# A change to a kernel

A Trainium2 kernel in Tile. Each change is traced through the code before it is run; then its result is given, and at the end why.

## The inputs

From the reference program:

~~~python
D_MODEL = 1024
BATCH = 1
SEQ = 256
DEPTH = 1
D_MIX = 2 * D_MODEL
D_SSD = D_MIX // 2
D_SC = D_MIX - D_SSD
SSD_HEADDIM = 64
SSD_HEADS = D_SSD // SSD_HEADDIM
SSD_GROUPS = 4
SSD_HPG = SSD_HEADS // SSD_GROUPS
SSD_STATE = 128
SSD_CONV = 4
D_XBC = D_SSD + 2 * SSD_GROUPS * SSD_STATE
CHUNK = 128
SC_GROUPS = 16
SC_CONV = 3
N_META = 16
META_PAD = CHUNK - N_META
IN_COLS = D_SSD + D_XBC + SSD_HEADS + 3 * D_SC
N_EXPERT_GROUPS = 4
EXPERTS_PER_GROUP = 4
N_EXPERTS = N_EXPERT_GROUPS * EXPERTS_PER_GROUP
TOP_K = 2
D_EXPERT = 512
EPS = 1e-6
kernel_name = "hymba_ssd_shortconv_hier_moe_block"
_drawn_inputs = setup_inputs
def setup_inputs(seed: int = 0) -> dict:
    key = jax.random.key(seed)
    ks = jax.random.split(key, 24)
    f32 = jnp.float32
    nrm = lambda k, shp, s: (jax.random.normal(k, shp, f32) * s)
    dt0 = jnp.exp(jax.random.uniform(ks[6], (DEPTH, SSD_HEADS), f32, np.log(1e-3), np.log(1e-1)))
    return {
        "x": jax.random.normal(ks[0], (BATCH, SEQ, D_MODEL), f32),
        "meta_tokens": nrm(ks[1], (N_META, D_MODEL), 1.0),
        "norm_mix": 1.0 + nrm(ks[2], (DEPTH, D_MODEL), 0.02),
        "w_in": nrm(ks[3], (DEPTH, D_MODEL, IN_COLS), D_MODEL ** -0.5),
        "ssd_conv_w": nrm(ks[4], (DEPTH, SSD_CONV, D_XBC), SSD_CONV ** -0.5),
        "ssd_conv_b": nrm(ks[5], (DEPTH, D_XBC), 0.02),
        "dt_bias": dt0 + jnp.log(-jnp.expm1(-dt0)),
        "A_log": jnp.log(jax.random.uniform(ks[7], (DEPTH, SSD_HEADS), f32, 1.0, 16.0)),
        "D_skip": 1.0 + nrm(ks[8], (DEPTH, SSD_HEADS), 0.1),
        "ssd_norm": 1.0 + nrm(ks[9], (DEPTH, D_SSD), 0.02),
        "sc_conv_w": nrm(ks[10], (DEPTH, SC_CONV, D_SC), SC_CONV ** -0.5),
        "sc_norm": 1.0 + nrm(ks[11], (DEPTH, D_SC), 0.02),
        "w_out": nrm(ks[12], (DEPTH, D_MIX, D_MODEL), D_MIX ** -0.5),
        "norm_ffn": 1.0 + nrm(ks[13], (DEPTH, D_MODEL), 0.02),
        "router_group_w": nrm(ks[14], (DEPTH, D_MODEL, N_EXPERT_GROUPS), D_MODEL ** -0.5),
        "router_group_b": nrm(ks[15], (DEPTH, N_EXPERT_GROUPS), 0.01),
        "router_expert_w": nrm(ks[16], (DEPTH, D_MODEL, N_EXPERTS), D_MODEL ** -0.5),
        "router_expert_b": nrm(ks[17], (DEPTH, N_EXPERTS), 0.01),
        "expert_w_gate": nrm(ks[18], (DEPTH, N_EXPERTS, D_MODEL, D_EXPERT), D_MODEL ** -0.5),
        "expert_w_up": nrm(ks[19], (DEPTH, N_EXPERTS, D_MODEL, D_EXPERT), D_MODEL ** -0.5),
        "expert_w_down": nrm(ks[20], (DEPTH, N_EXPERTS, D_EXPERT, D_MODEL), D_EXPERT ** -0.5),
        "norm_final": 1.0 + nrm(ks[21], (D_MODEL,), 0.02),
    }
def setup_inputs(seed=0):
    import zlib
    import numpy as np
    out = dict(_drawn_inputs(seed))
    spreads = {}
    factors = {'ssd_conv_b': 2.734,
     'ssd_norm': 2.791,
     'sc_norm': 4.348,
     'norm_ffn': 3.066,
     'router_group_b': 64.0,
     'router_expert_b': 6.744,
     'norm_final': 7.586}
    for name, (base, spread) in spreads.items():
        noise = np.random.default_rng([zlib.crc32(name.encode()), seed]).standard_normal(out[name].shape)
        drawn = base * np.exp(spread * noise) if base else spread * noise
        out[name] = __import__('jax').numpy.asarray(drawn.astype(out[name].dtype))
    for name, factor in factors.items():
        out[name] = (out[name] * factor).astype(out[name].dtype)
    return out
~~~

## The kernel

This version passes the check below. Parts that the changes do not touch are left out, as marked.

~~~python
import concourse.bass as bass
import concourse.tile as tile
from concourse import mybir
from concourse._compat import with_exitstack
from contextlib import ExitStack, nullcontext
F32 = mybir.dt.float32
F32R = mybir.dt.float32r
BF = mybir.dt.bfloat16
I32 = mybir.dt.int32
AF = mybir.ActivationFunctionType
OP = mybir.AluOpType
AX = mybir.AxisListType
PSUM = bass.MemoryType.PSUM
DRAM = bass.MemoryType.DRAM
L, NM, S, D = 272, 16, 256, 1024
KT = 8
# ... lines 17 to 22 stand in the diff
def raw(ap, offset, dims):
    return bass.AP(tensor=ap.tensor, offset=ap.offset + offset, ap=dims)
@with_exitstack
def body(ctx, tc, x, meta_tokens, norm_mix, w_in, ssd_conv_w, ssd_conv_b, dt_bias, A_log, D_skip,
         ssd_norm, sc_conv_w, sc_norm, w_out, norm_ffn, router_group_w, router_group_b,
# ... lines 28 to 30 left out
    V, A, G, T = nc.vector, nc.scalar, nc.gpsimd, nc.tensor
    ctx.enter_context(tc.manual_schedule())
    cp = ctx.enter_context(tc.tile_pool(name="consts", bufs=1))
    ps = ctx.enter_context(tc.tile_pool(name="psum", bufs=2, space=PSUM))
    dr = ctx.enter_context(tc.tile_pool(name="dram", bufs=1, space=DRAM))
    ring = ctx.enter_context(tc.tile_pool(name="ring", bufs=RING))
    def dump(name, ap):
        if dbg is not None and name in dbg:
            nc.sync.dma_start(dbg[name], ap)
    def slot(name, pool=None):
        return (pool or ring).tile([128, 2048], F32, name=name, tag="S")
    def bank(tag, name):
        return ps.tile([128, 512], F32, name=name, tag=tag, bufs=2)
    acc = [[ps.tile([128, 512], F32, name="acc%d%d" % (b, n), bufs=1) for n in range(2)] for b in range(2)]
    CH = [("B", 2048), ("C", 2560), ("xs0", 1024), ("xs1", 1536), ("z0", 0), ("z1", 512),
          ("c0", 4112), ("h0", 5136), ("b0", 3088), ("c1", 4624), ("h1", 5648), ("b1", 3600)]
    NIN = 2 * len(CH)
    NW = NIN + 8
    stream, home = {}, {}
    nload = [0, 0]
    between = []
    def load(n, pool=None):
        for j in range(nload[0], min(nload[0] + n, NW + 96)):
            nload[0] += 1
            if pool is None:
# ... lines 56 to 58 left out
            if j < NIN:
                w = w.rearrange("p (k c) -> p k c", k=KT)
                q = 2 if j == 0 else 1
                for i in range(q):
                    nc.sync.dma_start(w[:, :, i * (256 // q):(i + 1) * (256 // q)],
                                      raw(w_in, CH[j // 2][1] + 256 * (j % 2) + i * (256 // q),
                                          [[6160, 128], [128 * 6160, KT], [1, 256 // q]]))
                    for a in between[:3]:
                        nc.sync.dma_start(*a)
                    del between[:3]
            elif j < NW:
                w = w.rearrange("p (k c) -> p k c", k=2)
                nc.sync.dma_start(w, raw(w_out, (j - NIN) * 256 * D, [[D, 128], [128 * D, 2], [1, D]]))
            else:
                pair, r = divmod(j - NW, 12)
# ... lines 74 to 81 stand in the diff
    idt = cp.tile([128, 128], F32, name="idt")
    eps = cp.tile([128, 1], F32, name="eps")
    sl = cp.tile([128, CAP], F32, name="sl")
    gf = cp.tile([128, KT], F32, name="gf")
    rk = cp.tile([128, 2, NE], F32, name="rk")
    comb = cp.tile([128, 2, NE], F32, name="comb")
    fcol = cp.tile([128, KT], F32, name="fcol")
# ... lines 89 to 92 left out
    up = eu.enter_context(tc.tile_pool(name="upool", bufs=1, side="right"))
    es = ExitStack()
    bp = es.enter_context(tc.tile_pool(name="bconsts", bufs=1))
    wk = es.enter_context(tc.tile_pool(name="bwork", bufs=2))
    def small(name, cols=L):
        return wk.tile([128, L], F32, name=name, tag="s", bufs=3)[:, :cols]
    v = {}
    xt = slot("xt").rearrange("p (b d) -> p b d", b=2)
    sA = slot("sA")
    gmix = sA[:, 0:1024]
    mt, gmt, mu, blocks = (sA[:, 1024 + 128 * i:1152 + 128 * i] for i in range(4))
    ends = sA[:, 1536:1552]
    st = slot("sB")
    pr, jp, half, half2 = (st[:, 128 * i:128 * i + 128] for i in range(4))
    selr = st[:, 512:768].rearrange("p (a c) -> p a c", a=2)
    wdt = st[:, 768:896].rearrange("p (k c) -> p k c", k=KT)
    sC = slot("sC")
    Bt = sC[:, 0:1088].rearrange("p (g t) -> p g t", g=4)
    mask = sC[:, 1088:1488]
    upper, nupper, below = (sC[:, 1488 + 128 * i:1616 + 128 * i] for i in range(3))
    zero = sC[:, 1968:1969]
    wer = st[:, 896:1024].rearrange("p (k c) -> p k c", k=KT)
    wgr = sC[:, 1872:1904].rearrange("p (k c) -> p k c", k=KT)
    nc.sync.dma_start(mt, raw(meta_tokens, 0, [[128, 128], [1, 128]]))
    for b in range(2):
        for n in range(2):
            nc.sync.dma_start(xt[:, b, 512 * n:512 * n + 512], raw(x, 128 * D * b + 512 * n, [[D, 128], [1, 512]]))
        if b == 0:
# ... lines 121 to 127 stand in the diff
    norms = bp.tile([128, 8], F32, name="norms")
    row = lambda p, n: raw(p, 0, [[128, n], [1, 128]])
# ... lines 130 to 136 stand in the diff
                (wer, raw(router_expert_w, 0, [[16, 128], [2048, KT], [1, 16]])),
                (rbias[:, 0:4], raw(router_group_b, 0, [[0, 128], [1, 4]])),
                (rbias[:, 4:20], raw(router_expert_b, 0, [[0, 128], [1, 16]]))]
    load(6)
    G.iota(jp, pattern=[[1, 128]], base=0, channel_multiplier=-1, allow_small_or_imprecise_dtypes=True)
    V.memset(eps, EPS)
    V.tensor_scalar(idt, jp, 0.0, None, op0=OP.is_equal)
    warm = bp.tile([128, 1], F32, name="warm")
    A.activation(warm, eps, AF.Sqrt)
    G.iota(half[:2], pattern=[[1, 128]], base=64, channel_multiplier=-64, allow_small_or_imprecise_dtypes=True)
    G.iota(mask[:, 0:256], pattern=[[1, 256]], base=16, channel_multiplier=-1, allow_small_or_imprecise_dtypes=True)
    G.iota(mask[:, 256:400], pattern=[[1, 144]], base=0, channel_multiplier=-1, allow_small_or_imprecise_dtypes=True)
    lowm = bp.tile([128, 4, 4], F32, name="lowm")
    G.iota(lowm, pattern=[[1, 4], [-1, 4]], base=0, channel_multiplier=0, allow_small_or_imprecise_dtypes=True)
    V.memset(zero, 0.0)
    onesb = bp.tile([128, 128], BF, name="onesb")
# ... lines 153 to 155 left out
    f0 = slot("f0").bitcast(F32R)
    G.iota(sl, pattern=[[1, CAP]], base=-1024, channel_multiplier=0, allow_small_or_imprecise_dtypes=True)
    mean = bp.tile([128, 2, 32], F32, name="mean")
    V.memset(mean[:, 0], 1.0 / 256)
    V.memset(mean[:, 1], 0.0)
    V.memset(mean[0:64, 1, 0:16], 1.0 / 64)
    V.memset(mean[64:128, 1, 16:32], 1.0 / 64)
    V.tensor_scalar(upper, jp, 0.0, None, op0=OP.is_ge)
    V.tensor_scalar(nupper, jp, 0.0, -1.0, op0=OP.is_ge, op1=OP.mult)
    V.tensor_scalar(below, jp, 0.0, None, op0=OP.is_lt)
    sup = bp.tile([128, 128], BF, name="sup")
    V.tensor_scalar(sup, jp, 0.0, None, op0=OP.is_gt)
    uh = up.tile([128, KT, L], F32R, name="uh")
    ul = up.tile([128, KT, L], F32R, name="ul")
    un, rr = {}, {}
# ... lines 171 to 177 left out
        rr[b] = r = norms[:, b:b + 1]
# ... lines 179 to 186 left out
        A.activation(mu, mt, AF.Square, accum_out=norms[:, 2:3])
# ... lines 188 to 192 left out
        V.scalar_tensor_tensor(mu, mt, r, gmt, op0=OP.mult, op1=OP.mult)
# ... lines 194 to 201 left out
    def x_part(b, n, c0=0, c1=512):
        T.matmul(acc[b][n][:, c0:c1], idt, xt[:, b, 512 * n + c0:512 * n + c1], start=(c0 == 0), stop=False,
                 skip_group_check=True)
    def u_turn(b, q):
        t0 = NM + 128 * b
        p = bank(("pj", "m")[q], "up").rearrange("p (k t) -> p k t", k=4)
        for i in range(4):
            k = 4 * q + i
            T.transpose(p[:, i], un[b][:, k * 128:(k + 1) * 128], idt)
        A.activation(uh[:, 4 * q:4 * q + 4, t0:t0 + 128], p, AF.Copy)
        return p
    def u_low(b, q, p):
        t0 = NM + 128 * b
        V.tensor_tensor(ul[:, 4 * q:4 * q + 4, t0:t0 + 128], p,
                        uh[:, 4 * q:4 * q + 4, t0:t0 + 128].bitcast(F32), op=OP.subtract)
    units = [("dt", 0, 0, 0)]
    for j, (name, _) in enumerate(CH):
        t0 = {"B": 0, "C": 12, "x": 0, "z": NM, "c": 14, "h": 14, "b": NM}[name[0]]
        units += [(name, 2 * j + c // 2, c, t0) for c in range(4)]
    NU = len(units)
    units += [("o", NIN + k // 2, k, 0) for k in range(16)]
    at = {(u[0], u[2]): i for i, u in enumerate(units)}
    parts = {}
    def split_hi(i):
        if i >= len(units) or i in parts:
            return
        name, j, c, _ = units[i]
# ... lines 229 to 241 stand in the diff
            A.activation(parts[i][3], yt(c), AF.Copy)
    def split_lo(i):
        if i >= len(units):
# ... lines 245 to 252 stand in the diff
            V.tensor_tensor(yl, yt(c), yh.bitcast(F32), op=OP.subtract)
    def project(i):
# ... lines 255 to 265 stand in the diff
        for st_, mv in ((yh, wh), (yl, wh), (yh, wl)):
# ... lines 267 to 281 stand in the diff
        V.scalar_tensor_tensor(ab, at_, -1.0, at_, op0=OP.mult, op1=OP.max)
        A.activation(ee, ab, AF.Exp, scale=-1.0)
    def dt_softplus(n):
        hp = ab
        if n == 0:
            V.tensor_scalar(s2, ee, 2.0, None, op0=OP.add)
# ... lines 288 to 290 left out
            V.tensor_scalar(hp, zz, 1.0 / 17, None, op0=OP.mult)
        else:
            for c in ((15, 13, 11, 9), (7, 5, 3))[n - 1]:
                V.scalar_tensor_tensor(hp, hp, 1.0 / c, zz, op0=OP.add, op1=OP.mult)
    def dt_last():
        hp, dtt, dA = ab, v["dtt"], v["dA"]
        V.scalar_tensor_tensor(hp, hp, 1.0, s2, op0=OP.add, op1=OP.mult)
        V.tensor_scalar(at_, at_, 0.0, None, op0=OP.max)
        V.scalar_tensor_tensor(dtt.rearrange("p b h -> p (b h)"), hp, 2.0, at_, op0=OP.mult, op1=OP.add)
        V.scalar_tensor_tensor(dA, dtt, -1.0, ea[:, None, :].to_broadcast([128, 3, 16]), op0=OP.mult, op1=OP.mult)
    def dt_sums():
        dtt, dA = v["dtt"], v["dA"]
        kp = bank("m", "kp")
# ... lines 304 to 312 left out
        aT = wk.tile([128, 512], F32, name="r", tag="r")[:16, :S]
# ... lines 314 to 316 left out
        adr = dr.tile([16, S], F32, name="adr")
        nc.sync.dma_start(adr, aT)
        for a in range(2):
            v["abc", a] = slot("abc%d" % a).rearrange("p (h q) -> p h q", h=8)
            nc.sync.dma_start(v["abc", a], raw(adr, 8 * S * a, [[0, 128], [S, 8], [1, S]]))
        dump("dtt", dtt)
        dump("aT", aT)
    dcol = bp.tile([128, 8], F32, name="dcol")
    col = bp.tile([128, 128], F32, name="col")
    sel = bp.tile([128, 2, 128], F32R, name="sel")
    wr = bp.tile([128, KT, 32], F32, name="wr")
    four = bp.tile([128, 32], F32, name="four")
    cb = col[:, 0:16]
    cw = col[:, 16:80].rearrange("p (k t) -> p k t", k=4)
    scw = col[:, 80:104].rearrange("p (k t) -> p k t", k=3)
    gssd = col[:, 104:112]
    gsc = col[:, 112:120]
    gfr = col[:, 120:128]
    def columns():
        prp = bank("m", "prp")
        T.transpose(prp[:, :128], pr, idt)
        V.tensor_copy(col, prp[:, :128])
        A.activation(ea, alog, AF.Exp)
        V.tensor_scalar(mask, mask, 0.0, None, op0=OP.is_ge)
# ... lines 341 to 343 left out
        V.tensor_mul(half[:2], half[:2], half2[:2])
    def columns4():
        dkp = bank("m", "dkp")
        T.matmul(dkp[:, :8], half[:2], dsk, start=True, stop=True)
        V.tensor_copy(dcol, dkp[:, :8])
    def columns5():
        V.tensor_reduce(four, idt.rearrange("p (a c) -> p c a", a=4), axis=AX.X, op=OP.add)
        V.tensor_copy(selr[:, 0], four[:, 0:1].to_broadcast([128, 128]))
        V.tensor_copy(selr[:, 1, 0:64], four[:, 0:1].to_broadcast([128, 64]))
        V.tensor_copy(selr[:, 1, 64:128], four[:, 16:17].to_broadcast([128, 64]))
        V.tensor_copy(sel, selr)
    def columns3():
        V.tensor_tensor(wr[:, :, 0:4], wgr, gfr[:, :, None].to_broadcast([128, KT, 4]), op=OP.mult)
        V.tensor_tensor(wr[:, :, 4:20], wer, gfr[:, :, None].to_broadcast([128, KT, 16]), op=OP.mult)
        V.memset(wr[:, :, 20:32], 0.0)
        V.tensor_scalar(lowm, lowm, 0.0, 2e-38, op0=OP.is_le, op1=OP.mult)
    def xs_(t):
        return v["xs", t // 4][:, t % 4]
# ... lines 362 to 364 left out
    def cb_part(g):
        Ct, cbm = v["Ct"], v["cbm"]
        p = bank("m", "cbp")
# ... lines 368 to 372 left out
    def xdt_part(t):
        dtt = v["dtt"]
        p = bank("m", "xT").rearrange("p (b f) -> p b f", b=4)
        for b in range(2):
            T.transpose(p[:, b], xs_(t)[:, 128 * b:128 * (b + 1)], idt)
        T.transpose(p[:16, 2], xs_(t)[:, 256:272], idt)
        f = slice(128 * t, 128 * (t + 1))
        V.tensor_tensor(v["xdt"][:, 0:2, f].rearrange("p b (h d) -> p b h d", h=2),
                        p[:, 0:2].rearrange("p b (h d) -> p b h d", h=2),
                        dtt[:, 0:2, 2 * t:2 * t + 2][:, :, :, None].to_broadcast([128, 2, 2, 64]), op=OP.mult)
# ... lines 383 to 390 left out
        V.tensor_scalar(seg2, seg2, 0.0, None, op0=OP.min)
        A.activation(seg2, seg2, AF.Exp)
    def decay(g):
        seg = v["seg", g % 2]
# ... lines 395 to 402 left out
    def decay_cb(g):
        seg, seg2, cbm = v["seg", g % 2], v["seg2"], v["cbm"]
# ... lines 405 to 407 left out
    def y_part(g):
        seg, seg2, xdt, xdt2 = v["seg", g % 2], v["seg2"], v["xdt"], v["xdt2"]
        yp = bank("m", "yp").rearrange("p (t q) -> p t q", t=2)
        for tt in range(2):
            t = 2 * g + tt
            for w in range(3):
                for hf in range(2):
                    i = 2 * tt + hf
                    o = yp[64 * hf:64 * hf + 64, tt]
                    f = slice(128 * t + 64 * hf, 128 * t + 64 * hf + 64)
                    tpos = (0, 64 * hf)
                    if w == 0:
                        T.matmul(o, xdt[:, 0, f], seg[:, i, 0:256], start=True, stop=False, tile_position=tpos)
                    elif w == 1:
                        T.matmul(o[:, 112:256], xdt[:, 1, f], seg[:, i, 256:400], start=False, stop=False,
                                 tile_position=tpos)
                    else:
                        T.matmul(o[:, 240:256], xdt2[:, f], seg2[:, 4 * g + i], start=False, stop=True,
                                 tile_position=tpos)
        for tt in range(2):
            t = 2 * g + tt
            V.scalar_tensor_tensor(yt(t), xs_(t)[:, NM:], dcol[:, t:t + 1], yp[:, tt], op0=OP.mult, op1=OP.add)
    def z_silu():
        zs = v["zs"]
        for hf in range(2):
            A.activation(zs[:, 4 * hf:4 * hf + 4], zs[:, 4 * hf:4 * hf + 4], AF.Silu)
    def y_gate(hf):
        V.tensor_tensor(yt(4 * hf, 4), yt(4 * hf, 4), v["zs"][:, 4 * hf:4 * hf + 4], op=OP.mult)
    def squares(t, n):
        A.activation(v["ysq", t // 8][:, t % 8:t % 8 + n], v["y", t // 8][:, t % 8:t % 8 + n], AF.Square)
    def sums(key, t, n, kind):
        q = bank("m", "nq")[:, :S]
        for i in range(4):
            for a in range(n):
                T.matmul(q[32 * i:32 * i + 32], mean[:, kind], v["ysq", t // 8][:, t % 8 + n * i + a], start=(a == 0), stop=(a == n - 1),
                         tile_position=(0, 32 * i))
        r = small("nr", S)
        A.activation(r, q, AF.Sqrt, bias=eps)
        V.reciprocal(r, r)
        rh, rl = (wk.tile([128, 512], F32, name="r", tag="r")[:, :S].bitcast(F32R) for a in range(2))
# ... lines 448 to 466 stand in the diff
            n, o = L - f, f - t0
            s = small("cv", n)
            A.activation(s, p[:, o:o + n], AF.Identity, bias=cb[:, ft:ft + 1], scale=cw[:, 3, ft:ft + 1])
            for sh in (1, 2, 3):
                lo = max(0, sh - o)
                V.scalar_tensor_tensor(s[:, lo:], p[:, o - sh + lo:o - sh + n], cw[:, 3 - sh, ft:ft + 1],
                                       s[:, lo:], op0=OP.mult, op1=OP.add)
            rr["cv", i] = s
        elif name[0] == "z":
            A.activation(v["zs"][:, 4 * int(name[1]) + c], p, AF.Copy)
        elif name[0] == "c":
            A.activation(cc[:, c], p, AF.Copy)
# ... lines 479 to 484 left out
    def second(i):
        name, j, c, t0 = units[i]
        if name[0] in "BCx":
            dst = Bt[:, c] if name == "B" else v["Ct"][:, c] if name == "C" else xs_(4 * int(name[-1]) + c)
            A.activation(dst, rr.pop(("cv", i)), AF.Silu)
        elif name[0] == "h":
            t = 4 * int(name[1]) + c
            y = yt(8 + t)
            A.activation(y, cc[:, c, 2:258], AF.Copy, scale=scw[:, 2, t:t + 1])
# ... lines 494 to 498 left out
    def before(name, c, f, *a):
        pre.setdefault(at[name, c] if isinstance(name, str) else name, []).append((f, a))
    B, C, X0, Z = at["B", 0], at["C", 0], at["xs0", 0], at["z0", 0]
    before(B, 0, columns)
    before(B + 1, 0, dt_turn)
    for n in range(3):
        before(C + 1 + n, 0, dt_softplus, n)
    before(C + 4, 0, dt_last)
    before(C + 5, 0, dt_sums)
    before(X0, 0, columns2)
    before(X0 + 1, 0, columns3)
    before(X0 + 2, 0, columns4)
    before(X0 + 3, 0, columns5)
    for g in range(4):
        before(C + 3 + g, 0, cb_part, g)
    for t in range(8):
        before(X0 + 3 + t, 0, xdt_part, t)
    before(Z + 1, 0, decay2)
    for g in range(4):
        s_ = Z + 1 + 3 * g
        before(s_, 0, decay, g)
        before(s_ + 1, 0, decay_exp, g)
        before(s_ + 2, 0, decay_cb, g)
        before(s_ + 3, 0, y_part, g)
    before(Z + 13, 0, z_silu)
    before(Z + 14, 0, y_gate, 0)
    before(Z + 15, 0, y_gate, 1)
# ... lines 526 to 539 stand in the diff
            (X0 + 3, Z + 13, "xdt", 2, D), (Z, Z + 15, "zs", 8, S), (Z + 4, at["o", 7], ("y", 0), 8, S),
            (at["h0", 0], at["o", 15], ("y", 1), 8, S), (NU - 2, END, "yp", 8, S), (Z + 1, Z + 13, ("seg", 0), 4, 400),
            (Z + 1, Z + 13, ("seg", 1), 4, 400), (Z + 16, Z + 18, ("ysq", 0), 8, S),
            (at["b0", 0], at["o", 2], ("ysq", 1), 8, S), (at["c0", 0], at["b0", 0], "cc0", 4, 258),
            (at["c1", 0], at["b1", 0], "cc1", 4, 258), (END, END)] + 3 * [(0, END)] + [(0, at["h1", 0]), (0, 0)]
    def hold(i):
        for first_, _, *a in HELD:
            if first_ == i and a:
                w = slot("h%d" % len(v))
                v[a[0]] = w if len(a) == 1 else w[:, 0:a[1] * a[2]].rearrange("p (a b) -> p a b", a=a[1])
        if i == C:
# ... lines 551 to 557 left out
    def fill(i):
        used = lambda k: min((k + 1) // 2, NW)
        left = lambda k: RING - sum(h[0] <= k <= h[1] for h in HELD) + used(k)
        load(max(0, min(left(k) for k in range(i + 1, END + 1)) - nload[1]))
    V.tensor_reduce(ends, idt.rearrange("p (t k) -> p t k", k=KT), axis=AX.X, op=OP.add)
    V.tensor_copy(blocks.rearrange("p (t k) -> p t k", k=KT), ends[:, :, None].to_broadcast([128, NM, KT]))
# ... lines 564 to 569 stand in the diff
    u_squares(0)
    u_root(0)
    m_scale()
    x_part(0, 1, 0, 256)
    mp = m_turn()
# ... lines 575 to 594 left out
    for i, (name, j, c, t0) in enumerate(units):
# ... lines 596 to 629 left out
    hT, turned_ = {}, {}
# ... lines 631 to 636 left out
    last = [NU + 14, NU + 15]
    def h_copy(b, n, c0=0, c1=512):
# ... lines 639 to 667 left out
    def scores(b):
        V.scalar_tensor_tensor(lg[:, b], (rp, hq)[b][:, 0:20], rs[:, b:b + 1], rbias, op0=OP.mult, op1=OP.add)
    def places(b, step):
        if step == 0:
            l5 = lg[:, b].rearrange("p (s i) -> p s i", i=4)
            gt[b] = small("gt", 80).rearrange("p (s i j) -> p s i j", i=4, j=4)
            V.tensor_tensor(gt[b], l5[:, :, None, :].to_broadcast([128, 5, 4, 4]),
                            l5[:, :, :, None].to_broadcast([128, 5, 4, 4]), op=OP.subtract)
        elif step == 1:
            V.tensor_tensor(gt[b], gt[b], lowm[:, None].to_broadcast([128, 5, 4, 4]), op=OP.is_ge)
        elif step == 2:
            V.tensor_reduce(cnt[:, b], gt[b], axis=AX.X, op=OP.add)
        else:
            V.scalar_tensor_tensor(mem[:, b].rearrange("p (g i) -> p g i", g=4), cnt[:, b, 1:5], 1.5,
                                   cnt[:, b, 0][:, :, None].to_broadcast([128, 4, 4]), op0=OP.is_lt, op1=OP.is_gt)
    def ranks(b):
# ... lines 684 to 687 left out
        V.scalar_tensor_tensor(rk[:, b], mem[:, b], -1024.0, p, op0=OP.mult, op1=OP.add)
    def pick(P, pair, b):
        V.tensor_tensor(P[:, b], sl[:, None].to_broadcast([128, 2, CAP]),
                        rk[:, b, 2 * pair:2 * pair + 2][:, :, None].to_broadcast([128, 2, CAP]), op=OP.is_equal)
    def gather(b, q, p, i0=0, i1=4):
        for i in range(i0, i1):
            T.matmul(p[:, i], hh[:, b].rearrange("p (m k) -> p k m", k=KT)[:, 4 * q + i],
                     P[:, b].rearrange("p s c -> p (s c)"), start=(b == 0 and i == 0), stop=(b == 1),
                     skip_group_check=True)
    def busy(n, p):
        for i in range(n):
            T.matmul(p[:, 384:512], idt, idt, start=True, stop=True)
    for i in last:
        out_product(i, 0)
    for n in range(2):
        h_copy(0, n)
    for n in range(2):
        h_squares(0, n)
    h_first(0)
    for i in last:
# ... lines 708 to 716 left out
    out_product(last[0], 1, (1,))
    load(1)
    out_product(last[1], 1, (1,))
# ... lines 720 to 740 left out
    V.reciprocal(rs[:, 1:2], rs[:, 1:2])
    places(0, 3)
    h_scale(0)
    h_scale(1)
    for q in range(2):
        logits(1, q)
    logits_part(1)
    ranks(0)
    P = bp.tile([128, 2, 2, CAP], F32, name="P")
    pick(P, 0, 0)
    logits_sum(1)
    scores(1)
    xp = [bank(tag, "xp").rearrange("p (k t) -> p k t", k=4) for tag in ("pj", "m")]
    gather(0, 0, xp[0])
    for i in range(4):
        places(1, i)
    gather(0, 1, xp[1], 0, 2)
    ranks(1)
    gather(0, 1, xp[1], 2, 4)
    pick(P, 0, 1)
    A.activation(selg[:, 0, 0:1], eps, AF.Exp)
    for b in range(2):
        T.matmul(rp[0:1, 96:112], onesb[:, 0:1], mem[:, b], start=(b == 0), stop=(b == 1))
    most = cp.tile([1, 1], F32, name="most")
    mosti = cp.tile([1, 1], I32, name="mosti")
    V.tensor_reduce(most, rp[0:1, 96:112], axis=AX.X, op=OP.max)
    V.tensor_copy(mosti, most)
    for q in range(2):
        gather(1, q, xp[q])
    es.close()
    wk = ctx.enter_context(tc.tile_pool(name="dwork", bufs=1, reuse_waits="tile"))
    free = []
    dump("hh", hh)
    def refill(n):
        for i in range(n):
            if nload[0] < NW + 96:
                load(1, free.pop(0))
    def weights(tm):
# ... lines 779 to 782 left out
        V.tensor_reduce(mx, l10, axis=AX.X, op=OP.max)
        V.tensor_tensor(ex, l10, mx[:, :, None].to_broadcast([128, 10, 4]), op=OP.subtract)
        A.activation(ex, ex, AF.Exp)
        V.tensor_scalar(top, cnt, 1.5, None, op0=OP.is_lt)
        V.memset(top[:, :, 0], 1.0)
        V.tensor_tensor(ex, ex, top.rearrange("p b s i -> p (b s) i"), op=OP.mult)
# ... lines 789 to 803 left out
    def back(P, cm):
# ... lines 805 to 807 left out
        for s in range(2):
            for b in range(2):
                T.matmul(p[64 * s:64 * s + 64, 256:259], P[:, b, s], cm[:, b, s], start=(b == 0), stop=(b == 1),
                         tile_position=(0, 64 * s))
        PT = wk.tile([128, S], F32R, name="PT", tag="PT")
        ws = wk.tile([128, 1], F32, name="ws", tag="ws")
        A.activation(PT, p[:, 0:256], AF.Copy)
        V.tensor_reduce(ws, p[:, 256:259], axis=AX.X, op=OP.add)
        return PT, ws
    def half_product(o, X, w, k, c, first_, last_):
        for s in range(2):
            T.matmul(o[64 * s:64 * s + 64], X[:, 128 * k + 64 * s:128 * k + 64 * s + 64], w[:, s, c],
                     start=first_, stop=last_, tile_position=(0, 64 * s))
    def turned(hb, hd=None):
        hbk = hb.rearrange("p (m k) -> p k m", k=4)
        p = bank("m", "hbp")
        for k in range(4):
            T.transpose(p[:, 128 * k:128 * (k + 1)], hbk[:, k], idt)
        if hd is None:
            hd = wk.tile([128, 512], F32, name="hd", tag="Yl")
        V.tensor_copy(hd, p)
        return hd
    def weighed(y, ws, Y=None):
        Yh, Yl = Y or [wk.tile([128, 512], F32R, name=n, tag=n) for n in ("Yh", "Yl")]
        A.activation(Yh, y, AF.Copy, scale=ws)
        V.scalar_tensor_tensor(Yl, y, ws, Yh.bitcast(F32), op0=OP.mult, op1=OP.subtract)
        return Yh, Yl
    def scatter(b, n, PT, Y, stop=False):
# ... lines 836 to 843 stand in the diff
                      p.rearrange("p (k m) -> p k m", k=4))
    def w_of(pair, kind, q):
        return stream[NW + 12 * pair + 4 * kind + q]
    def rows(X, p, q):
        V.tensor_tensor(X[:, 4 * q:4 * q + 4], p, gf[:, 4 * q:4 * q + 4][:, :, None].to_broadcast([128, 4, 128]),
                        op=OP.mult)
    h3 = wk.tile([128, 2, D], BF, name="h3")
    tm = wk.tile([128, S], F32, name="tm", tag="PT")
    X = wk.tile([128, KT, 128], F32, name="X")
    for q in range(2):
        rows(X, xp[q], q)
    weights(tm)
    ws0 = wk.tile([128, 1], F32, name="ws", tag="ws")
    P = wk.tile([128, 2, 2, CAP], BF, name="P", bufs=2)
# ... lines 858 to 861 left out
    rem = [wk.tile([128, 512], F32R, name="rem", tag=t).bitcast(BF) for t in ("Yh", "Yl")]
    for b in range(2):
        A.activation(hparts[0][b], hh[:, b], AF.Copy)
        if b == 0:
            A.activation(ws0, eps, AF.Silu)
        V.tensor_tensor(hh[:, b], hh[:, b], hparts[0][b], op=OP.subtract)
        A.activation(hparts[1][b], hh[:, b], AF.Copy)
        V.tensor_tensor(rem[b], hh[:, b], hparts[1][b], op=OP.subtract)
# ... lines 870 to 886 left out
    def over():
        with tc.For_i(0, NE // 2, 1) as iv:
# ... lines 889 to 904 left out
            for r in range(1, S // CAP):
# ... lines 906 to 908 left out
                Xo = wk.tile([128, KT, 128], F32, name="X")
# ... lines 910 to 922 left out
                for n in range(2):
# ... lines 924 to 927 left out
                    for b in range(2):
                        scatter(b, n, PTo, Yo)
    rv = nc.values_load(mosti, min_val=0, max_val=S)
    left = {}
    s3 = wk.tile([128, 2], F32, name="s3")
    s4 = wk.tile([128, 2, 2], F32, name="s4")
    for pair in range(8):
        last = pair == 7
        Xf = X.rearrange("p k t -> p (k t)")
        for kind in range(2):
            g = bank("pj", "gu")
            for k in range(KT):
                half_product(g, Xf, w_of(pair, kind, k // 2), k, slice(k % 2 * 512, k % 2 * 512 + 512), k == 0,
                             k == KT - 1)
                if k % 2:
                    used(1)
                for f in left.pop((kind, k), []):
                    f()
            if kind == 0:
                hb = wk.tile([128, 512], F32, name="hb", tag="Yh")
                A.activation(hb, g, AF.Silu)
                if last:
                    ff = slot("fin", free.pop(0))
                    dg, fin = ff[:, 0:1024].rearrange("p (k m) -> p k m", k=KT), ff[:, 1024:2048]
                    oo = slot("o", free.pop(0)).rearrange("p (b d) -> p b d", b=2)
                    on1 = oo[:, 0, 0:128]
# ... lines 954 to 959 stand in the diff
                        pick(Pn, pair + 1, b)
            else:
                V.tensor_mul(hb, hb, g)
        if last:
# ... lines 964 to 986 stand in the diff
        Y = weighed(ys[0], ws)
        def rest(PT=PT, ws=ws, y=ys[1], Y=Y):
            for b in range(2):
                scatter(b, 0, PT, Y)
            return weighed(y, ws)
        keep = []
        left[0, 1] = [lambda f=rest, k=keep: k.append(f())]
# ... lines 994 to 1018 stand in the diff
    root(0)
    V.reciprocal(s3[:, 0:1], s3[:, 0:1])
    for n in range(2):
        squares_of(1, n)
    norm_part(0, 0, 256)
    first_sum(1)
    root(1)
# ... lines 1026 to 1033 stand in the diff
def kernel(**inputs):
    import numpy as _np
    import concourse.bacc as _bacc
    from concourse.bass_utils import run_bass_kernel_spmd as _run
    nc = _bacc.Bacc("TRN2", target_bir_lowering=False, num_devices=1)
    arrays, args = {}, {}
    for name in _INS:
        a = _np.ascontiguousarray(inputs[name])
        arrays["in_" + name] = a
        args[name] = nc.dram_tensor("in_" + name, a.shape, mybir.dt.from_np(a.dtype), kind="ExternalInput").ap()
    o = nc.dram_tensor("out_0", (1, S, D), F32, kind="ExternalOutput").ap()
# ... lines 1045 to 1048 left out
~~~

## The check

Each version is built for the chip and then run in the instruction-level simulator with its race detector on. The run must end, and the outputs must be finite and agree with the reference within bounds. A version can fail by a data race, a semaphore race, a deadlock, NaN or inf, wrong values, a read of memory that it has not written, or a refusal by the build. The simulator fills memory that was never written with NaN and refuses most reads of bytes that still belong to an earlier tile. Tile gives a tile its slot at its first write; tiles of one tag take their slots in the order in which the code first writes them, while other ready work may be reordered; a deadlock over slots is found when the kernel is built.

## Change 1, to the kernel above

~~~diff
--- before.py
+++ after.py
@@ -17,6 +17,8 @@
 NE, CAP = 16, 64
 EPS = 1e-6
 RING, RING2 = 21, 3
+HALVES = [(0, 512), (512, 512)]
+ENDS = [(0, 512), (512, 256), (768, 256)]
 DUM = 5
 def on_pool(name, c):
     return name not in ("o", "dt") and c % 2 == (name != "c1")
@@ -74,8 +76,7 @@
                 kind, q = divmod(r, 4)
                 src = (expert_w_gate, expert_w_up, expert_w_down)[kind]
                 w = w.rearrange("p (s c) -> p s c", s=2)
-                for c in range(0, 1024, 512 if j == NW + 95 else 1024):
-                    n = 512 if j == NW + 95 else 1024
+                for c, n in ENDS if j == NW + 95 else HALVES if j == NW + 94 else [(0, 1024)]:
                     nc.sync.dma_start(w[:, :, c:c + n], raw(src, 2 * pair * D * 512 + 1024 * q + c,
                                                             [[4096, 128], [D * 512, 2], [1, n]]))
             stream[j] = w
@@ -121,7 +122,8 @@
             nc.sync.dma_start(gmt, raw(norm_mix, 0, [[0, 16], [128, 8], [1, 128]]))
             nc.sync.dma_start(gmix, raw(norm_mix, 0, [[0, 128], [1, D]]))
     nc.sync.dma_start(wdt, raw(w_in, 3072, [[6160, 128], [128 * 6160, KT], [1, 16]]))
-    dtb = bp.tile([16, 1], F32, name="dtb")
+    dtb = bp.tile([32, 1], F32, name="dtb")
+    V.memset(dtb, 0.0)
     dsk = bp.tile([2, 8], F32, name="dsk")
     rbias = bp.tile([128, 20], F32, name="rbias")
     alog, ea, ones, nones = (sC[:, 1904 + 16 * i:1920 + 16 * i] for i in range(4))
@@ -130,7 +132,7 @@
     between += [(pr[a:a + n, :], row(p, n)) for p, a, n in (
         (ssd_conv_b, 0, 16), (ssd_conv_w, 16, 64), (sc_conv_w, 80, 24), (ssd_norm, 104, 8), (sc_norm, 112, 8),
         (norm_ffn, 120, 8))]
-    between += [(dtb, raw(dt_bias, 0, [[1, 16], [1, 1]])), (alog, raw(A_log, 0, [[0, 128], [1, 16]])),
+    between += [(dtb[:16], raw(dt_bias, 0, [[1, 16], [1, 1]])), (alog, raw(A_log, 0, [[0, 128], [1, 16]])),
                 (dsk, raw(D_skip, 0, [[1, 2], [2, 8]])), (gf, raw(norm_ffn, 0, [[KT, 128], [1, KT]])),
                 (fcol, raw(norm_final, 0, [[KT, 128], [1, KT]])),
                 (wgr, raw(router_group_w, 0, [[4, 128], [512, KT], [1, 4]])),
@@ -229,13 +231,14 @@
         if name == "o":
             src = stream[j][:, c % 2]
         else:
-            src = wdt if name == "dt" else stream[j][:, :, c % 2 * 128:c % 2 * 128 + 128]
+            src = wdt if i == 0 else stream[j][:, :, c % 2 * 128:c % 2 * 128 + 128]
         f = slot("f%d" % i).bitcast(F32R) if i else f0
         h, l = f[:, 0:1024], f[:, 1024:2048]
         if name != "o":
             h, l = (t.rearrange("p (k c) -> p k c", k=KT) for t in (h, l))
-        m = slice(0, 128 if i or name == "o" else 16)
-        A.activation(h if name == "o" else h[:, :, m], src, AF.Copy)
+        if i == 0:
+            h, l = h[:, :, 0:16], h[:, :, 16:32]
+        A.activation(h, src, AF.Copy)
         parts[i] = [src, h, l]
         if name == "o":
             parts[i] += [v["yp"][:, 2 * (c % 4) + a].bitcast(F32R) for a in range(2)]
@@ -245,8 +248,6 @@
             return
         name, j, c, _ = units[i]
         src, h, l = parts[i][:3]
-        if i == 0:
-            h, l = h[:, :, 0:16], l[:, :, 0:16]
         (G if on_pool(name, c) else V).tensor_tensor(l, src, h.bitcast(F32), op=OP.subtract)
         if name == "o":
             yh, yl = parts[i][3:]
@@ -255,11 +256,12 @@
         name, j, c, t0 = units[i]
         _, wh, wl = parts.pop(i)
         p = bank("pj", "p_%s_%d" % (name, c))[:, :L - t0]
-        n = 0
-        for st_, mv in ((wh, uh), (wl, uh), (wh, ul)):
+        w0 = f0[:, 0:1024].rearrange("p (k c) -> p k c", k=KT)
+        terms = ((wh, uh), (wl, uh), (wh, ul)) if i else ((w0, uh), (w0, ul))
+        for st_, mv in terms:
             for k in range(KT):
-                T.matmul(p, st_[:, k, :], mv[:, k, t0:], start=(n == 0), stop=(n == 3 * KT - 1))
-                n += 1
+                T.matmul(p, st_[:, k, :], mv[:, k, t0:], start=(k == 0 and st_ is terms[0][0] and mv is uh),
+                         stop=(k == KT - 1 and mv is ul))
         return p
     def out_product(i, b, ns=(0, 1)):
         wh, wl, yh, yl = parts[i][1:]
@@ -267,15 +269,16 @@
             for n in ns:
                 T.matmul(acc[b][n], st_[:, 128 * b:128 * (b + 1)], mv[:, 512 * n:512 * (n + 1)],
                          start=False, stop=False, skip_group_check=True)
-    araw = sA[:16, 0:L]
+    araw = sA[:32, 0:L]
+    stack = sA[:32, 1552:1568]
     tm = sA[:, 288:528]
     at_, ab, ee, s2, zz = (tm[:, 48 * i:48 * i + 48] for i in range(5))
     kk = bp.tile([128, 64], F32, name="kk")
     def dt_turn():
         tp = bank("m", "tp")
         for b in range(2):
-            T.transpose(tp[:, 16 * b:16 * b + 16], araw[:, 128 * b:128 * (b + 1)], idt[:16, :16])
-        T.transpose(tp[:16, 32:48], araw[:, 256:272], idt[:16, :16])
+            T.matmul(tp[:, 16 * b:16 * b + 16], araw[:, 128 * b:128 * (b + 1)], stack, start=True, stop=True)
+        T.matmul(tp[:16, 32:48], araw[:, 256:272], stack, start=True, stop=True)
         V.memset(at_[:, 32:48], 0.0)
         V.tensor_copy(at_[:, 0:32], tp[:, 0:32])
         V.tensor_copy(at_[:16, 32:48], tp[:16, 32:48])
@@ -448,19 +451,22 @@
         V.tensor_copy(rh, r)
         V.tensor_tensor(rl, r, rh.bitcast(F32), op=OP.subtract)
         rr[key] = (rh, rl)
-    def scaled(key, t, n, kind, i, gcol):
-        q = bank("m", "nb")[:, :S]
-        rows = slice(32 * i, 32 * i + 32)
+    def spread(key, kind):
+        qs = [bank("m", "nb").rearrange("p (a t) -> p a t", a=2) for a in range(2)]
         for a in range(2):
-            T.matmul(q, sel[rows, kind], rr[key][a][rows], start=(a == 0), stop=(a == 1), tile_position=(32 * i, 0))
+            for i in range(4):
+                T.matmul(qs[i // 2][:, i % 2], sel[32 * i:32 * i + 32, kind], rr[key][a][32 * i:32 * i + 32],
+                         start=(a == 0 and i % 2 == 0), stop=(a == 1), tile_position=(32 * i, 0), skip_group_check=True)
+        rr[key] = qs
+    def scaled(key, t, n, i, gcol):
         for a in range(n):
             c = n * i + a
             y = yt(t + c)
-            V.scalar_tensor_tensor(y, y, gcol[:, c:c + 1], q, op0=OP.mult, op1=OP.mult)
+            V.scalar_tensor_tensor(y, y, gcol[:, c:c + 1], rr[key][i // 2][:, i % 2], op0=OP.mult, op1=OP.mult)
     def first(i, p):
         name, j, c, t0 = units[i]
         if name == "dt":
-            V.tensor_scalar(araw, p[:16], dtb, None, op0=OP.add)
+            V.tensor_scalar(araw, p[:32], dtb, None, op0=OP.add)
         elif name[0] in "BCx":
             ft = {"B": 8 + c, "C": 12 + c}.get(name, 4 * int(name[-1]) + c if name[0] == "x" else 0)
             f = NM if name == "C" else 0
@@ -526,14 +532,17 @@
     before(Z + 16, 0, squares, 0, 4)
     before(Z + 17, 0, squares, 4, 4)
     before(Z + 18, 0, sums, "ssd", 0, 2, 0)
+    before(Z + 20, 0, spread, "ssd", 0)
     for i in range(4):
-        before(Z + 20 + i, 0, scaled, "ssd", 0, 2, 0, i, gssd)
-    before("c1", 2, sums, 0, 8, 1, 1)
+        before(Z + 20 + i, 0, scaled, "ssd", 0, 2, i, gssd)
+    before("h1", 0, sums, 0, 8, 1, 1)
+    before("h1", 2, spread, 0, 1)
     for i in range(4):
-        before(at["h1", i], 0, scaled, 0, 8, 1, 1, i, gsc)
+        before(at["h1", 2] + i, 0, scaled, 0, 8, 1, i, gsc)
     before("o", 2, sums, 1, 12, 1, 1)
+    before("o", 4, spread, 1, 1)
     for i in range(4):
-        before("o", 4 + i, scaled, 1, 12, 1, 1, i, gsc[:, 4:8])
+        before("o", 4 + i, scaled, 1, 12, 1, i, gsc[:, 4:8])
     END = len(units)
     HELD = [(0, 0), (0, C + 4), (0, X0 + 3), (0, C + 6), (C, Z + 13, "CX"), (C + 3, Z + 13, "CB"), (C + 3, Z + 4),
             (C + 3, Z + 10), (X0, Z + 7, ("xs", 0), 4, L), (X0 + 4, Z + 13, ("xs", 1), 4, L),
@@ -564,6 +573,7 @@
     for i in range(DUM):
         T.matmul(acc[0][0][:, 0:128], idt, idt, start=True, stop=True)
     V.tensor_copy(f0, zero.to_broadcast([128, 2048]))
+    V.tensor_add(stack, idt[:32, 0:16], idt[:32, 16:32])
     t = {}
     m_sums()
     x_part(0, 0)
@@ -836,8 +846,8 @@
         for part in Y:
             T.matmul(acc[b][n], PT[:, 128 * b:128 * (b + 1)], part, start=False,
                      stop=stop and part is Y[-1], skip_group_check=True)
-    def fin_part(q):
-        p = bank("pj", "fp")
+    def fin_part(q, tag):
+        p = bank(tag, "fp")
         for i in range(4):
             T.matmul(p[:, 128 * i:128 * i + 128], on1, dg[:, 4 * q + i], start=True, stop=True)
         V.tensor_copy(fin.rearrange("p (m k) -> p k m", k=KT)[:, 4 * q:4 * q + 4],
@@ -954,6 +964,8 @@
                     V.memset(on1, 1.0)
                     V.tensor_tensor(dg, idt[:, None].to_broadcast([128, KT, 128]),
                                     fcol[:, :, None].to_broadcast([128, KT, 128]), op=OP.mult)
+                    left[1, 1] = [lambda: fin_part(0, "pj")]
+                    left[1, 3] = [lambda: fin_part(1, "m")]
                 if not last:
                     Pn = wk.tile([128, 2, 2, CAP], BF, name="P", bufs=2)
                     for b in range(2):
@@ -964,23 +976,19 @@
             with tc.If(rv > CAP):
                 over()
             A.activation(s3[:, 0:1], eps, AF.Sqrt)
+            hd = turned(hb)
         PT, ws = back(P, cparts[:, :, 2 * pair:2 * pair + 2])
         if not last:
             X = wk.tile([128, KT, 128], F32, name="X")
             gather3(Pn, X, 0)
-        else:
-            fin_part(0)
-        hd = turned(hb)
-        if not last:
+            hd = turned(hb)
             gather3(Pn, X, 1)
             P = Pn
-        else:
-            fin_part(1)
-        ys = [bank("m", "yd") for n in range(2)]
+        ys = [bank(tag, "yd") for tag in (("m", "m", "pj") if last else ("m", "m"))]
         for k in range(4):
             w = w_of(pair, 2, k)
-            for n in range(2):
-                half_product(ys[n], hd, w, k, slice(512 * n, 512 * n + 512), k == 0, k == 3)
+            for y, (c, n) in zip(ys, ENDS if last else HALVES):
+                half_product(y[:, 0:n], hd, w, k, slice(c, c + n), k == 0, k == 3)
             used(1)
         if last:
             break
@@ -994,25 +1002,30 @@
         left[0, 3] = [lambda b=b, PT=PT, k=keep: scatter(b, 1, PT, k[0]) for b in range(2)]
     w = wk.tile([128, KT, 128], F32R, name="X").rearrange("p k t -> p (k t)")
     Y1 = ff[:, 0:512]
-    Y = weighed(ys[0], ws, [wk.tile([128, 512], F32R, name="Yh", tag="Yh"), w[:, 512:1024]])
-    A.activation(Y1[:, 0:256], ys[1][:, 0:256], AF.Copy, scale=ws)
-    V.tensor_scalar(Y1[:, 256:512], ys[1][:, 256:512], ws, None, op0=OP.mult)
+    Yh, Yl = wk.tile([128, 512], F32R, name="Yh", tag="Yh"), w[:, 512:1024]
+    A.activation(Yh, ys[0], AF.Copy, scale=ws)
+    for n in range(2):
+        A.activation(Y1[:, 256 * n:256 * n + 256], ys[1 + n][:, 0:256], AF.Copy, scale=ws)
+    V.scalar_tensor_tensor(Yl, ys[0], ws, Yh.bitcast(F32), op0=OP.mult, op1=OP.subtract)
     for b in range(2):
-        scatter(b, 0, PT, Y[:1])
+        scatter(b, 0, PT, [Yh])
     for b in range(2):
-        scatter(b, 0, PT, Y[1:], True)
-        scatter(b, 1, PT.bitcast(F32), [Y1], True)
+        for c in range(2):
+            T.matmul(acc[b][1][:, 256 * c:256 * c + 256], PT.bitcast(F32)[:, 128 * b:128 * (b + 1)],
+                     Y1[:, 256 * c:256 * c + 256], start=False, stop=True, skip_group_check=True)
+            if c == 0:
+                scatter(b, 0, PT, [Yl], True)
     def norm_part(b, c0, w):
         c = slice(c0, c0 + w)
         V.scalar_tensor_tensor(oo[:, b, c], acc[b][c0 // 512][:, c0 % 512:c0 % 512 + w], s3[:, b:b + 1], fin[:, c],
                                op0=OP.mult, op1=OP.mult)
-        (nc.sync, A)[c0 // 512].dma_start(raw(out, b * 128 * D + c0, [[D, 128], [1, w]]), oo[:, b, c])
+        (A if c0 == 512 else nc.sync).dma_start(raw(out, b * 128 * D + c0, [[D, 128], [1, w]]), oo[:, b, c])
     def squares_of(b, n):
         A.activation(oo[:, b, 512 * n:512 * n + 512], acc[b][n], AF.Square, accum_out=s4[:, b, n:n + 1])
+    def first_sum(b):
+        V.tensor_scalar(s4[:, b, 0:1], s4[:, b, 0:1], 1.0 / D, EPS, op0=OP.mult, op1=OP.add)
     def root(b):
         A.activation(s3[:, b:b + 1], s4[:, b, 1:2], AF.Sqrt, bias=s4[:, b, 0:1], scale=1.0 / D)
-    def first_sum(b):
-        V.tensor_scalar(s4[:, b, 0:1], s4[:, b, 0:1], 1.0 / D, EPS, op0=OP.mult, op1=OP.add)
     squares_of(0, 0)
     first_sum(0)
     squares_of(0, 1)
@@ -1026,8 +1039,9 @@
     norm_part(0, 256, 256)
     norm_part(0, 512, 512)
     V.reciprocal(s3[:, 1:2], s3[:, 1:2])
-    for n in range(2):
-        norm_part(1, 512 * n, 512)
+    norm_part(1, 0, 512)
+    norm_part(1, 512, 256)
+    norm_part(1, 768, 256)
 _INS = ["x", "meta_tokens", "norm_mix", "w_in", "ssd_conv_w", "ssd_conv_b", "dt_bias", "A_log", "D_skip",
         "ssd_norm", "sc_conv_w", "sc_norm", "w_out", "norm_ffn", "router_group_w", "router_group_b",
         "router_expert_w", "router_expert_b", "expert_w_gate", "expert_w_up", "expert_w_down", "norm_final"]
~~~

### Trace

1. Hunks in order.
- `HALVES`, `ENDS`: column ranges, used by the last two weight loads (j = NW+94, NW+95).
- `dtb` becomes [32,1], is memset to 0, and the DMA fills `dtb[:16]`.
- `split_hi`/`split_lo`: for unit 0, h and l become columns 0:16 and 16:32 of each k block of `f0[:, 0:1024]`.
- `project`: unit 0 uses the terms (w0,uh), (w0,ul).
- `araw` grows to 32 partitions; new `stack = sA[:32, 1552:1568]`; `dt_turn` uses matmuls.
- `scaled` splits into `spread` (two "m" banks, row-tiled matmuls) and `scaled`; `first` reads `p[:32]`.
- The schedule of `sums`, `spread`, `scaled` moves.
- `stack` is written by `tensor_add`.
- `fin_part` takes a tag and is deferred through `left`.
- Last pair: `turned` moves up, `ys` has three banks, the tail is rewritten, output DMAs are split further.

2. Loads. For j = NW+95 the ranges (0,512), (512,256), (768,256) cover 0..1024; for NW+94, (0,512), (512,512). Every column is written once, and the source offset keeps `+ c`.

3. dt projection. `V.tensor_copy(f0, zero.to_broadcast([128, 2048]))` zeroes f0, so w0 columns 32:128 are zero and initialised. w0 holds the high part in columns 0:16 and the low part in 16:32. Output partitions 0:16 get wh·(uh+ul), 16:32 get wl·(uh+ul). `start` is true only for k=0 with `mv is uh`; in the second term `mv` is ul, so it is false. `stop` falls on k=7 of ul. One group of 16 matmuls results.

4. `first`: `araw = p[:32] + dtb`. Rows 16:32 of `dtb` are zero from the memset, rows 0:16 come from the DMA, traced later on the same tile, so Tile's WAW tracking orders it. `araw` occupies columns 0:272 of sA, below `tm` at 288.

5. `stack`. Does it overlap? `ends` is 1536:1552, `stack` 1552:1568: disjoint. `idt[:32, 0:16] + idt[:32, 16:32]` gives stack[p,j] = 1 for p = j or p = j+16; both inputs start at partition 0. The matmul gives out[t,j] = araw[j,t] + araw[j+16,t], the transposed sum of high and low parts. K=32 with both operands at partition 0, one row tile. Each `start=True` clears bits, not data, so columns 0:16, 16:32 and 32:48 of `tp` all survive. `stack` is written before the unit loop that calls `dt_turn`.

6. `spread`, matmuls by hand. `qs[0]`, `qs[1]` are one bank each, viewed [128, 2, 256].
- a=0, i=0: `qs[0][:, 0]`, tile (0,0), start true.
- a=0, i=1: `qs[0][:, 1]`, tile (32,0), start false.
- a=0, i=2: `qs[1][:, 0]`, tile (64,0), start true.
- a=0, i=3: `qs[1][:, 1]`, tile (96,0), start false.
- a=1: the same four targets, all start false.
Written-bits: i=0 clears the whole bank on all four quadrants, since `sel[rows, kind]` has 128 columns. i=1 finds its bits clear and overwrites; a=1 accumulates. The arithmetic is right.

7. Do two row tiles write one bank at the same time? i=0 and i=1 are adjacent on TensorE, use row tiles 0 and 32, and both write partitions 0:128 of the bank `qs[0]`. The Trainium skill, "TensorE: Matmul & The Clock Gate", states that K=32 matmuls in distinct row groups run concurrently, starting about 4 ns apart. The Trainium skill, "PSUM — Partial Sum Buffer", states that different row tiles cannot access one bank at once, that software must synchronise them, and that such writes raise the collision error at four or more columns; disjoint columns do not help. Here each writes 256 columns. Tile gives two TensorE instructions queue order only, which does not cover row tiles; the safe form gives each row tile its own PSUM tile. The removed `scaled` had that form: one `bank("m", "nb")` per i, both matmuls from the same row tile. In the new loop no wait stands between i=0 and i=1: both operands, `sel` and `rr[key][0]`, are already waited for at i=0. `skip_group_check=True` adds no wait. The pair i=2, i=3 on `qs[1]` is the same. This is a bank conflict, first met at `spread("ssd", 0)` at unit Z+20.

8. "m" slots around `spread`, bufs=2. With B=1, C=5, X0=9, Z=17: c0=25, h0=29, b0=33, c1=37, h1=41, b1=45, NU=49.
- Z+18=35: `sums` "ssd" takes one "m" bank, read at once.
- 37: `spread` takes both; `scaled` reads them at 37..40.
- 41: `sums` key 0 takes one, after the last read at 40.
- 43: `spread`; reads at 43..46.
- 51 `sums`, 53 `spread`, reads 53..56.
`y_part` ends at Z+13=30. No printed "m" allocation falls inside a held window, so no slot cycle follows from these lines. Lines 596 to 629 are left out. `spread` is registered before `scaled` at the same unit, so `rr[key]` is replaced first.

9. Consumers of the scaled values. `yt(8..11)` are scaled by unit 46; the "o" units read `yt(c)` two units ahead, from unit 47 on. `yt(12+i)` is scaled at o 4+i, before o 12. `ysq,1` is held from b0 to o 2, and `sums` at 41 lies within.

10. `fin_part` in the last pair. kind 1: `g` is "pj"; the kind-0 `g` was read by Silu, so `fin_part(0,"pj")` at k=1 gets the other slot. `fin_part(1,"m")` at k=3: `left[0,1]` has consumed both `ys` of pair 6 by then, so "m" is free. `on1` and `dg` are written after kind 0. `fin` is `ff[:, 1024:2048]`, `Y1` is `ff[:, 0:512]` over `dg`, written after its last read.

11. Order in the last pair. `turned`: one "m" bank, copied to `hd` (tag "Yl"), whose previous holder was consumed by `left[0,3]`. `back` takes its bank on left-out lines. `ys` takes m, m, pj; kind-1 `g` is released by `tensor_mul`, the fin bank by its copy. `half_product` uses column tiles (0,0), (0,64), which may share a bank. `y[:, 0:n]` with 512, 256, 256 covers all 1024 columns.

12. Tail. `Y1[:, 0:256]` from `ys[1]`, `Y1[:, 256:512]` from `ys[2]`. `ys[0]` is read by ScalarE then VectorE, and the latter depends on `Yh`. The matmuls into `acc[b][1]` halves use start false onto bits already set by `x_part`/`out_product`, so they add. Output DMAs cover b=1 as 512+256+256 and b=0 as 256+256+512, from queues allowed to issue plain copies.

13. Weighing. The dt path, loads and tail trace correctly. The one fault is step 7: unsynchronised row-tile writes into one bank, present in program order on every schedule. It is expected to be reported as a PSUM bank conflict at unit 37; a refusal at build for the same pair is the lesser alternative, and a pass would need the detector to ignore row tiles.

Verdict before the run: it fails with a data race (chance of passing: 22 in 100).

### Result

The version failed with a data race.

~~~text
PsumBankConflict: PSUM bank conflict (core 0): PE WRITE(nb_1752) and the earlier PE WRITE(nb_1752) both use PSUM bank 7, partitions 0-31, and nothing orders them: the earlier instruction is PE instruction #1015 and engine PE is only synchronized with PE instructions through #966. PSUM collision: two Tensor Engine matmuls from different row tiles (stationary operands at SBUF partitions 0 and 32, tiling mode 32x128) write the same PSUM bank quadrant (partitions 0-127 and 0-127) without ordering. The PE array runs different row tiles of one tiling mode concurrently; on trn2 this is NRT error 1004 (PSUM_COLLISION) at 4 or more fp32 columns per matmul and silently wrong sums at 1-2 columns.
Prior Instruction I-1754 :  PE Matmult wait:S[DVE_49]>=249 out=[dt.float32@nb_1752_set:[[512, 128], [1, 256]]] in=[dt.float32r@r_1685_set:[[512, 32], [1, 256]], dt.float32r@sel_169_set:[[256, 32], [1, 128]]] start_tensor_calc=True stop_tensor_calc=False tile_size=(32, 128) tile_position=(0, 0) 
Current Instruction I-1755 :  PE Matmult out=[dt.float32@nb_1752_set+256:[[512, 128], [1, 256]]] in=[dt.float32r@r_1685_set+16384:[[512, 32], [1, 256]], dt.float32r@sel_169_set+8192:[[256, 32], [1, 128]]] start_tensor_calc=False stop_tensor_calc=False tile_size=(32, 128) tile_position=(32, 0) 
~~~

## Trying a fix

Step 7 found this fault. PE #1015 is its a=0, i=1 matmul (I-1755, tile_position (32, 0), column offset 256 of `nb_1752`), after I-1754 from row tile 0; PE is synchronized only through #966. Each row tile in flight needs its own bank, so `spread` must take two tiles at a time.

~~~diff
--- before.py
+++ after.py
@@ -452,16 +452,16 @@
         V.tensor_tensor(rl, r, rh.bitcast(F32), op=OP.subtract)
         rr[key] = (rh, rl)
-    def spread(key, kind):
-        qs = [bank("m", "nb").rearrange("p (a t) -> p a t", a=2) for a in range(2)]
+    def spread(key, kind, i0):
+        for i in (i0, i0 + 1):
+            rr["nb", key, i] = bank("m", "nb")[:, :S]
         for a in range(2):
-            for i in range(4):
-                T.matmul(qs[i // 2][:, i % 2], sel[32 * i:32 * i + 32, kind], rr[key][a][32 * i:32 * i + 32],
-                         start=(a == 0 and i % 2 == 0), stop=(a == 1), tile_position=(32 * i, 0), skip_group_check=True)
-        rr[key] = qs
+            for i in (i0, i0 + 1):
+                T.matmul(rr["nb", key, i], sel[32 * i:32 * i + 32, kind], rr[key][a][32 * i:32 * i + 32],
+                         start=(a == 0), stop=(a == 1), tile_position=(32 * i, 0))
     def scaled(key, t, n, i, gcol):
         for a in range(n):
             c = n * i + a
             y = yt(t + c)
-            V.scalar_tensor_tensor(y, y, gcol[:, c:c + 1], rr[key][i // 2][:, i % 2], op0=OP.mult, op1=OP.mult)
+            V.scalar_tensor_tensor(y, y, gcol[:, c:c + 1], rr["nb", key, i], op0=OP.mult, op1=OP.mult)
     def first(i, p):
         name, j, c, t0 = units[i]
@@ -533,13 +533,16 @@
     before(Z + 17, 0, squares, 4, 4)
     before(Z + 18, 0, sums, "ssd", 0, 2, 0)
-    before(Z + 20, 0, spread, "ssd", 0)
+    for i in (0, 2):
+        before(Z + 20 + i, 0, spread, "ssd", 0, i)
     for i in range(4):
         before(Z + 20 + i, 0, scaled, "ssd", 0, 2, i, gssd)
     before("h1", 0, sums, 0, 8, 1, 1)
-    before("h1", 2, spread, 0, 1)
+    for i in (0, 2):
+        before(at["h1", 2] + i, 0, spread, 0, 1, i)
     for i in range(4):
         before(at["h1", 2] + i, 0, scaled, 0, 8, 1, i, gsc)
     before("o", 2, sums, 1, 12, 1, 1)
-    before("o", 4, spread, 1, 1)
+    for i in (0, 2):
+        before("o", 4 + i, spread, 1, 1, i)
     for i in range(4):
         before("o", 4 + i, scaled, 1, 12, 1, i, gsc[:, 4:8])
~~~

Row tiles 0 and 32 now write two banks. Row tiles 64 and 96 come two units later and reuse those slots only after VectorE has read them, which orders the writes. Both `spread` calls precede the `scaled` call of their unit, and `rr[key]` keeps its two parts. The `r` tiles live two units longer, still before the next `sums`. A second fault in the rewritten tail, partly on left-out lines, is the main risk. Chance of passing: 84 in 100.

The patched version passed the check.

The pass shows that the two-at-a-time `spread` runs clean in the simulator; it was not run on a chip. The patch cures the fault: no bank is written by two row tiles without VectorE reads between. It gives up part of the change, since the four spreads of a key no longer stand together, and the second pair waits for the `scaled` reads of the first. The try numbers one instruction wrongly: the message gives PE #1015 to the earlier matmul, which is I-1754 (a=0, i=0), and the matmul that met it is I-1755 (a=0, i=1).

## Why change 1 failed

The Trainium skill, "PSUM — Partial Sum Buffer", decides it: different row tiles may not write one bank at once, and software must synchronise them. Before the change, `scaled` took one `bank("m", "nb")` per i, with both matmuls from one row tile, and a slot came round again only after VectorE had read it. A chip would be harmed: at 256 columns the page gives the collision error.

The trace in hindsight. The forecast of a failure was right, and step 7 decided it. One clause of step 10 is false: `left[0, 1]` reads only `ys[1]` of pair 6, while `ys[0]` was read earlier by `Y = weighed(ys[0], ws)`; both banks are still read before `fin_part(1, "m")`, so its conclusion holds. The result settles the doubt of step 13: the build accepted the pair and the detector models row tiles. Step 8 flagged its left-out loop lines; step 9 used the left-out `yt`, and step 11 rested on left-out lines of `back`. The failing run stopped before the last pair, so it did not test steps 10 to 12. The patched version ran to the end with those lines unchanged, which supports them as a whole but proves no one hunk alone.

To carry over. When a change packs several small-K matmuls into one PSUM tile, list each one's `tile_position` row, target bank and output partitions. Matmuls from different row tiles of one tiling mode that write the same 32-partition quadrant of a bank need separate banks, or a wait or an explicit drain between them, even on disjoint columns.
